# A change to a kernel

A Trainium2 kernel in Tile for eight cores. Each change is traced through the code before it is run; then its result is given, and at the end why.

## The inputs

From the reference program:

~~~python
D_MODEL = 1024
BATCH = 1
SEQ = 1024
DEPTH = 1
HEAD_DIM = 64
MIX_WIDTH = D_MODEL
A_HEADS = (MIX_WIDTH // 2) // HEAD_DIM
A_KV_HEADS = 2
A_GROUP = A_HEADS // A_KV_HEADS
B_HEADS = (MIX_WIDTH // 2) // HEAD_DIM
WINDOW = 128
BLOCK = 128
D_FF = 4 * D_MODEL
EPS = 1e-6
A_Q_W = A_HEADS * HEAD_DIM
A_KV_W = A_KV_HEADS * HEAD_DIM
B_W = B_HEADS * HEAD_DIM
IN_SPLITS = tuple(np.cumsum([A_Q_W, A_KV_W, A_KV_W, B_W, B_W, B_W]).tolist())
IN_WIDTH = A_Q_W + 2 * A_KV_W + 3 * B_W + B_HEADS
kernel_name = "hybrid_swa_sinks_fox_sqrelu"
_drawn_inputs = setup_float32
def setup_float32(seed: int = 0) -> dict:
    key = jax.random.key(0)
    ks = jax.random.split(key, 14)
    f32 = jnp.float32
    x = jax.random.normal(ks[0], (BATCH, SEQ, D_MODEL), f32)
    attn_norm_g = 1.0 + 0.02 * jax.random.normal(ks[1], (D_MODEL,), f32)
    w_in = jax.random.normal(ks[2], (D_MODEL, IN_WIDTH), f32) * D_MODEL ** -0.5
    b_forget = 2.0 + 0.5 * jax.random.normal(ks[3], (B_HEADS,), f32)
    q_norm_a = 1.0 + 0.02 * jax.random.normal(ks[4], (HEAD_DIM,), f32)
    k_norm_a = 1.0 + 0.02 * jax.random.normal(ks[5], (HEAD_DIM,), f32)
    sink_logits = 0.5 * jax.random.normal(ks[6], (A_HEADS,), f32)
    q_norm_b = 1.0 + 0.02 * jax.random.normal(ks[7], (HEAD_DIM,), f32)
    k_norm_b = 1.0 + 0.02 * jax.random.normal(ks[8], (HEAD_DIM,), f32)
    w_out = jax.random.normal(ks[9], (MIX_WIDTH, D_MODEL), f32) * MIX_WIDTH ** -0.5
    mlp_norm_g = 1.0 + 0.02 * jax.random.normal(ks[10], (D_MODEL,), f32)
    w_up = jax.random.normal(ks[11], (D_MODEL, D_FF), f32) * D_MODEL ** -0.5
    w_down = jax.random.normal(ks[12], (D_FF, D_MODEL), f32) * D_FF ** -0.5
    return {"x": x, "attn_norm_g": attn_norm_g, "w_in": w_in, "b_forget": b_forget,
            "q_norm_a": q_norm_a, "k_norm_a": k_norm_a, "sink_logits": sink_logits,
            "q_norm_b": q_norm_b, "k_norm_b": k_norm_b, "w_out": w_out,
            "mlp_norm_g": mlp_norm_g, "w_up": w_up, "w_down": w_down}
def setup_float32(seed=0):
    import zlib
    import numpy as np
    out = dict(_drawn_inputs(seed))
    spreads = {}
    factors = {'attn_norm_g': 4.898,
     'q_norm_a': 8.0,
     'k_norm_a': 8.0,
     'q_norm_b': 8.0,
     'k_norm_b': 8.0,
     'mlp_norm_g': 8.97,
     'sink_logits': 8.0}
    for name, (base, spread) in spreads.items():
        noise = np.random.default_rng([zlib.crc32(name.encode()), seed]).standard_normal(out[name].shape)
        drawn = base * np.exp(spread * noise) if base else spread * noise
        out[name] = __import__('jax').numpy.asarray(drawn.astype(out[name].dtype))
    for name, factor in factors.items():
        out[name] = (out[name] * factor).astype(out[name].dtype)
    return out
def setup_inputs():
    return {k: jnp.asarray(v).astype(jnp.bfloat16) for k, v in setup_float32(0).items()}
~~~

## The kernel

This version passes the check below.

~~~python
import ml_dtypes
import numpy as np
import concourse.bass as bass
import concourse.tile as tile
from concourse import mybir
from concourse.kernels.custom_comms.operand import DstId, get_peer_info, remote_transfer
from concourse.libnrt import PhysicalAddress, logical_to_physical_core_id
F32 = mybir.dt.float32
BF = mybir.dt.bfloat16
FP = mybir.dt.float16
ALU = mybir.AluOpType
ACT = mybir.ActivationFunctionType
AX = mybir.AxisListType
P = 128
NB = 8
GROUPS = [list(range(8))]
TG = [(0, 3), (3, 8)]
NEG = -1.0e30
EPS = 1e-6
MANUAL = {mybir.EngineType.PE, mybir.EngineType.Activation, mybir.EngineType.DVE, mybir.EngineType.Pool}
def input_shard_spec():
    return {}
def core_on_chip(arm, r):
    lg = arm.logical - arm.logical % 8 + r
    return PhysicalAddress.from_phys(logical_to_physical_core_id(lg, arm.node_id_4), node_id=arm.node_id_4)
def split_mask(mask):
    bits = [1 << b for b in range(16) if mask >> b & 1]
    n = len(bits) // 8
    return [sum(bits[g * n : (g + 1) * n]) for g in range(8)]
def tables():
    q = np.arange(P)[:, None]
    k = np.arange(P)[None, :]
    ident = np.eye(P, dtype=np.float32)
    causal = np.where(k <= q, 0.0, NEG).astype(np.float32)
    tri = (q <= k).astype(np.float32)
    ones = np.ones((P, P), np.float32)
    cst = np.concatenate([ident, causal, causal.T, tri, ones], 1)
    ab = np.zeros((8, P, 4 * P), np.float32)
    for h in range(8):
        s = 2.0 ** -(h + 1)
        diag = np.where(k <= q, -s * (q - k), NEG)
        prev = np.where(k > q, -s * (q + P - k), NEG)
        ab[h] = np.concatenate([prev, diag, prev.T, diag.T], 1)
    return cst.astype(ml_dtypes.bfloat16), ab.astype(ml_dtypes.bfloat16)
def kernel(tc, ins, outs):
    nc = tc.nc
    pid_s = nc.sync.partition_id()
    pid_g = nc.gpsimd.partition_id()
    pid_a = nc.scalar.partition_id()
    cst_np, ab_np = tables()
    cst_d = nc.inline_tensor(cst_np, name="cst_tab")
    ab_d = nc.inline_tensor(ab_np, name="ab_tab")
    x = ins["x"][0]
    w_in = ins["w_in"].rearrange("(c p) e -> p c e", p=P)
    w_out = ins["w_out"]
    w_up = ins["w_up"].rearrange("(c p) e -> p c e", p=P)
    w_down = ins["w_down"].rearrange("(c p) e -> p c e", p=P)
    out = outs[0][0]
    nc.scalar.preload_act_table_set("natural_log_exp_and_others")
    from contextlib import ExitStack
    with ExitStack() as st:
        cp = st.enter_context(tc.sbuf_pool(name="const", bufs=1))
        wp = st.enter_context(tc.sbuf_pool(name="wts", bufs=1))
        sp = st.enter_context(tc.sbuf_pool(name="work", bufs=2))
        ps = st.enter_context(tc.psum_pool(name="ps", bufs=1))
        xlo = wp.tile([P, 4, 1024], BF, name="xlo", tag="xlo")
        xhi = wp.tile([P, 4, 1024], BF, name="xhi", tag="wd1_2")
        xT = [(xlo if i < 4 else xhi)[:, i % 4, :].rearrange("p (c t) -> p c t", c=8) for i in range(NB)]
        x0 = cp.tile([P, 1024], BF, name="x0")
        cst = cp.tile([P, 5 * P], BF, name="cst")
        wraw = wp.tile([P, 8, 512], BF, name="wraw", tag="wd1_3")
        g1r = cp.tile([8, P], BF, name="g1r")
        nc.sync.dma_start(out=x0[:], in_=x[0:P, :])
        nc.scalar.dma_start(out=cst[:, 0:P], in_=cst_d[:, 0:P])
        nc.scalar.dma_start(out=g1r[:], in_=ins["attn_norm_g"].rearrange("(c p) -> c p", p=P))
        wslot = wraw[:, :, 0:384].rearrange("p c (g u e) -> p c g u e", g=3, u=2)
        def wload(eng, pid, c0, g, u):
            col = (768 + 512 * g + pid * 64) if u == 0 else (pid * 64 if g == 0 else 384 + 128 * g + (pid // 4) * 64)
            cs = slice(c0, c0 + 4)
            eng.dma_start(out=wslot[:, cs, g, u, :], in_=w_in[:, cs, bass.ds(col, 64)])
        for c0, g in ((0, 0), (0, 1), (4, 0), (4, 1), (4, 2)):
            wload(nc.sync, pid_s, c0, g, 0)
        for c0, g in ((0, 0), (0, 1), (4, 0), (4, 1)):
            wload(nc.scalar, pid_a, c0, g, 1)
        wload(nc.gpsimd, pid_g, 0, 2, 0)
        wload(nc.gpsimd, pid_g, 0, 2, 1)
        nc.gpsimd.dma_start(out=wraw[:, :, 384:385], in_=w_in[:, :, bass.ds(2304 + pid_g, 1)])
        wload(nc.gpsimd, pid_g, 4, 2, 1)
        nc.sync.dma_start_transpose(out=xT[1], in_=x[P : 2 * P, :])
        sb = cp.tile([P, 2], BF, name="sb")
        for o, n in enumerate(("sink_logits", "b_forget")):
            nc.sync.dma_start(
                out=sb[:, o : o + 1],
                in_=ins[n][bass.ds(pid_s, 1)].rearrange("(o f) -> o f", o=1).broadcast_to([P, 1]),
            )
        gq = cp.tile([P, 4, 64], BF, name="gq")
        for o, n in enumerate(("q_norm_b", "q_norm_a", "k_norm_b", "k_norm_a")):
            nc.gpsimd.dma_start(
                out=gq[:, o, :], in_=ins[n].rearrange("(o f) -> o f", o=1).broadcast_to([P, 64])
            )
        nc.sync.dma_start_transpose(out=xT[2], in_=x[2 * P : 3 * P, :])
        nc.sync.dma_start(out=cst[:, P:], in_=cst_d[:, P:])
        abm = cp.tile([P, 4 * P], BF, name="abm")
        nc.sync.dma_start(out=abm[:], in_=ab_d[bass.ds(pid_s, 1), :, :].rearrange("o p f -> (o p) f"))
        for i in range(3, NB):
            nc.sync.dma_start_transpose(out=xT[i], in_=x[i * P : (i + 1) * P, :])
        g2 = cp.tile([P, 8], BF, name="g2")
        nc.sync.dma_start(out=g2[:], in_=ins["mlp_norm_g"].rearrange("(c p) -> p c", p=P))
        xown = cp.tile([P, 1024], BF, name="xown")
        nc.sync.dma_start(
            out=xown[:],
            in_=x.rearrange("(i r a) d -> r i a d", i=8, r=8)[bass.ds(pid_s, 1)].rearrange("o i a d -> (o i) a d"),
        )
        wo = wp.tile([P, 8, 1024], BF, name="wo")
        for j in range(4):
            for z in range(2):
                nc.sync.dma_start(
                    out=wo[64 * z : 64 * z + 64, 2 * j : 2 * j + 2, :],
                    in_=w_out[z * 512 + j * 128 : z * 512 + (j + 1) * 128, :].rearrange("(r p) e -> p r e", p=64),
                )
        wu = [wp.tile([P, 8, 512], BF, name=f"wu{j}", tag=f"wu{j}") for j in range(8)]
        for j in range(8):
            n = 2 if j < 3 else 1
            for c in range(0, 8, n):
                nc.sync.dma_start(
                    out=wu[j][:, c : c + n, :], in_=w_up[:, c : c + n, j * 512 : (j + 1) * 512]
                )
        wd = [[wp.tile([P, 8, 512], BF, name=f"wd{h}_{j}", tag=f"wd{h}_{j}") for j in range(4)] for h in range(2)]
        for h in range(2):
            for j in range(4):
                for c in range(8):
                    nc.sync.dma_start(
                        out=wd[h][j][:, c : c + 1, :],
                        in_=w_down[:, j * 8 + c : j * 8 + c + 1, h * 512 : (h + 1) * 512],
                    )
        man = tc.manual_schedule(engines=MANUAL)
        st.enter_context(man)
        epsb = cp.tile([P, 1], F32, name="epsb")
        nc.vector.memset(epsb[:], EPS)
        onesb = cp.tile([P, 1], BF, name="onesb")
        nc.vector.memset(onesb[:], 1.0)
        qkT = cp.tile([P, 4, 1024], FP, name="qkT")
        vab = cp.tile([P, NB, 2, 65], BF, name="vab")
        nc.vector.memset(vab[:, :, :, 64:65], 1.0)
        tsrc = [cp.tile([P, 4, P], FP, name=f"tsrc{i}") for i in range(3)]
        maug = [cp.tile([P, 2, P], FP, name=f"maug{i}") for i in range(2)]
        es = [cp.tile([P, 2], F32, name=f"es{i}") for i in range(2)]
        for i in range(3):
            nc.vector.memset(tsrc[i][:], 0.0)
            nc.vector.memset(tsrc[i][:, 2:4, 64:65], 64.0)
            nc.vector.memset(tsrc[i][:, 0:1, 65:67], 64.0)
        for i in range(2):
            nc.vector.memset(maug[i][:], 0.0)
            nc.vector.memset(es[i][:], 0.0)
        spsum = cp.tile([P, 1], F32, name="spsum")
        nc.vector.memset(spsum[:], 0.0)
        idb = cst[:, 0:P]
        idf = cp.tile([P, P], FP, name="idf")
        nc.vector.tensor_copy(idf[:], idb)
        g1f = cp.tile([P, 8], F32, name="g1f")
        g1p = ps.tile([P, 8], BF, name="g1p", tag="tq")
        nc.tensor.transpose(g1p[:], g1r[:], idb[0:8, 0:8])
        nc.vector.tensor_copy(g1f[:], g1p[:])
        win = cp.tile([P, 8, 385], FP, name="win", tag="win")
        def scale_win(cs):
            for c in cs:
                if c % 4 < 3:
                    nc.vector.tensor_scalar(
                        out=win[:, c, :], in0=wraw[:, c, 0:385], scalar1=g1f[:, c : c + 1], scalar2=None, op0=ALU.mult
                    )
                else:
                    nc.scalar.activation(
                        out=win[:, c, :], in_=wraw[:, c, 0:385], func=ACT.Copy, scale=g1f[:, c : c + 1]
                    )
        recv = [cp.tile([16 * (b - a), 8, P], BF, name=f"recv{g}") for g, (a, b) in enumerate(TG)]
        S = {}
        R = {}
        def T0():
            tp = ps.tile([P, 8, P], BF, name="tp", tag="tp")
            for c in range(8):
                nc.tensor.transpose(tp[:, c, :], x0[:, c * P : (c + 1) * P], idb)
            warm = ps.tile([P, 4, P], BF, name="warm", tag="tq")
            for k in range(40):
                nc.tensor.transpose(warm[:, k % 4, :], idb, idb)
            nc.vector.tensor_copy(xT[0], tp[:])
        def Tsq(i):
            R["sqx", i] = sqx = sp.tile([P, 8, P], BF, name="sqx", bufs=3)
            (nc.vector if i < 4 else nc.gpsimd).tensor_tensor(out=sqx[:], in0=xT[i], in1=xT[i], op=ALU.mult)
        def J1(i):
            S[i] = {}
            pj = ps.tile([P, 512], F32, name="pj", tag="tp" if i % 2 else "pj")
            S[i]["pj"] = pj
            for c in range(6):
                nc.tensor.matmul(pj[:, 0:385], xT[i][:, c, :], win[:, c, :], start=(c == 0), stop=False)
        def J2(i):
            sqx, pj = R["sqx", i], S[i]["pj"]
            for c in range(6, 8):
                nc.tensor.matmul(pj[:, 0:385], xT[i][:, c, :], win[:, c, :], start=False, stop=(c == 7))
            for c in range(8):
                nc.tensor.matmul(pj[:, 385:386], sqx[:, c, :], onesb[:], start=(c == 0), stop=(c == 7))
        def N1(i):
            b = S[i]
            b["pjs"] = pj = sp.tile([P, 386], F32, name="pjs")
            nc.scalar.copy(pj[:], b["pj"][:, 0:386])
        def N1b(i):
            b = S[i]
            pj = b["pjs"]
            b["r"] = r = sp.tile([P, 1], F32, name="r")
            nc.scalar.activation(out=r[:], in_=pj[:, 385:386], func=ACT.Ln, scale=1.0 / 1024, bias=epsb[:])
            b["sq"] = sq = sp.tile([P, 256], F32, name="sq", bufs=1)
            nc.scalar.activation(out=sq[:], in_=pj[:, 0:256], func=ACT.Square)
            nc.scalar.activation(out=r[:], in_=r[:], func=ACT.Exp, scale=-0.5)
            b["pg"] = pg = sp.tile([P, 256], F32, name="pg", bufs=1)
            nc.gpsimd.tensor_tensor(out=pg[:], in0=pj[:, 0:256], in1=gain[:], op=ALU.mult)
            if i < 4 or i == 7:
                VB(i)
        def VB(i):
            nc.gpsimd.tensor_scalar(
                out=vab[:, i, :, 0:64], in0=S[i]["pjs"][:, 256:384].rearrange("p (g d) -> p g d", g=2),
                scalar1=S[i]["r"][:], scalar2=None, op0=ALU.mult,
            )
        def A1(i):
            b = S[i]
            b["z"] = z = sp.tile([P, 1], F32, name="z")
            nc.scalar.activation(
                out=z[:], in_=b["pjs"][:, 384:385], func=ACT.Identity, scale=b["r"][:], bias=R["sbf"][:, 1:2]
            )
            yield
            b["a"] = a = sp.tile([P, 1], F32, name="a")
            nc.scalar.activation(out=a[:], in_=z[:], func=ACT.Abs)
            yield
            nc.scalar.activation(out=a[:], in_=a[:], func=ACT.Exp, scale=-1.0)
            yield
            nc.scalar.activation(out=a[:], in_=a[:], func=ACT.Ln, bias=1.0)
        def N2(i):
            b = S[i]
            pj = b["pjs"]
            b["v"] = v = sp.tile([P, 1], F32, name="v")
            nc.vector.tensor_scalar(
                out=v[:], in0=pj[:, 385:386], scalar1=64 * EPS / 1024, scalar2=64 * EPS * EPS,
                op0=ALU.mult, op1=ALU.add,
            )
            yield
            b["rs"] = rs = sp.tile([P, 4], F32, name="rs")
            nc.vector.tensor_reduce(
                out=rs[:], in_=b["sq"][:].rearrange("p (g d) -> p g d", g=4), axis=AX.X, op=ALU.add
            )
        def N3(i):
            b = S[i]
            rs = b["rs"]
            nc.scalar.activation(out=rs[:], in_=rs[:], func=ACT.Ln, bias=b["v"][:])
            nc.scalar.activation(out=rs[:], in_=rs[:], func=ACT.Exp, scale=-0.5)
        def TS(i):
            b = S[i]
            rs = b["rs"]
            nc.vector.tensor_tensor(
                out=tsrc[i % 3][:, :, 0:64],
                in0=b["pg"][:].rearrange("p (g d) -> p g d", g=4),
                in1=rs[:].unsqueeze(2).broadcast_to([P, 4, 64]),
                op=ALU.mult,
            )
        def N5(i):
            b = S[i]
            spl = sp.tile([P, 1], F32, name="spl")
            nc.vector.scalar_tensor_tensor(
                out=spl[:], in0=b["z"][:], scalar=0.0, in1=b["a"][:], op0=ALU.min, op1=ALU.subtract
            )
            yield
            hl = R["hl", i]
            nc.vector.tensor_copy(hl[:, 0:1], spl[:])
            yield
            nc.vector.tensor_tensor(out=hl[:, 1:2], in0=spl[:], in1=hl[:, 0:1], op=ALU.subtract)
            R["spl"] = spl
        def H(i):
            if i < NB - 1:
                spl = R["spl"]
                nc.gpsimd.tensor_tensor(out=spsum[:], in0=spsum[:], in1=spl[:], op=ALU.add)
                R["hl", i + 1] = h2 = sp.tile([P, 4], FP, name="hl", bufs=3)
                nc.gpsimd.tensor_copy(h2[:, 2:3], spsum[:])
                nc.gpsimd.tensor_tensor(out=h2[:, 3:4], in0=spsum[:], in1=h2[:, 2:3], op=ALU.subtract)
        def C(i, own=True):
            hl = R["hl", i]
            R["c1"] = c1 = S[i]["pj"][:, 400:401] if own else R["acc"][:, 130:131]
            nc.tensor.matmul(c1, tri, hl[:, 0:1], start=True, stop=False)
            nc.tensor.matmul(c1, tri, hl[:, 1:2], start=False, stop=(i == 0))
            if i > 0:
                nc.tensor.matmul(c1, ones, hl[:, 2:3], start=False, stop=False)
                nc.tensor.matmul(c1, ones, hl[:, 3:4], start=False, stop=True)
        def CE(i):
            c1 = R["c1"]
            ts = tsrc[i % 3]
            nc.vector.tensor_scalar(
                out=ts[:, 2, 65:66], in0=c1, scalar1=-1.0 / 64, scalar2=None, op0=ALU.mult
            )
            yield
            nc.vector.scalar_tensor_tensor(
                out=ts[:, 2, 66:67], in0=c1, scalar=-1.0 / 64, in1=ts[:, 2, 65:66], op0=ALU.mult, op1=ALU.subtract
            )
        def Q(i):
            ts = tsrc[i % 3]
            S[i]["tq"] = tq = ps.tile([P, 4, P], FP, name="tq", tag="tq")
            for s in range(4):
                nc.tensor.transpose(tq[:, s, :], ts[:, s, :], idf[:])
        def QE(i):
            nc.vector.tensor_copy(qkT[0:67, :, i * P : (i + 1) * P], S[i]["tq"][0:67, :, :])
        def chunks(i):
            lo = 0 if i > 0 else 1
            blks = [("A", s) for s in range(lo, 2)] + [("B", j) for j in range(i + 1)]
            return [blks[a : a + 4] for a in range(0, len(blks), 4)], lo
        def S1(i):
            t0 = slice(i * P, (i + 1) * P)
            chs, lo = chunks(i)
            S[i]["s1"] = []
            for ci, ch in enumerate(chs):
                s = ps.tile([P, 512], F32, name="s", tag="s", bufs=4)
                nA = sum(1 for t, _ in ch if t == "A")
                bl = [j for t, j in ch if t == "B"]
                if nA:
                    a0 = (i - 1 + lo) * P
                    nc.tensor.matmul(s[:, 0 : nA * P], idb, abm[:, lo * P : 2 * P], start=True, stop=False)
                    nc.tensor.matmul(
                        s[:, 0 : nA * P], qkT[0:67, 1, t0], qkT[0:67, 3, a0 : (i + 1) * P], start=False, stop=True
                    )
                if bl:
                    b0, b1 = bl[0], bl[-1]
                    has_d = b1 == i
                    nc.tensor.matmul(
                        s[:, nA * P : (nA + len(bl)) * P], qkT[0:67, 0, t0], qkT[0:67, 2, b0 * P : (b1 + 1) * P],
                        start=True, stop=not has_d,
                    )
                    if has_d:
                        e = nA + len(bl)
                        nc.tensor.matmul(
                            s[:, (e - 1) * P : e * P], idb, cmask[:, 0:P], start=False, stop=True
                        )
                S[i]["s1"].append((s, nA, len(bl)))
        def MAX(i):
            S[i]["mx"] = mx = sp.tile([P, 4], F32, name="mx")
            nb = 0
            for s, nA, nB in S[i]["s1"]:
                if nA == nB:
                    nc.vector.reduce_max(
                        mx[:, 0:2], s[:, 0 : (nA + nB) * P].rearrange("p (g f) -> p g f", g=2), axis=AX.X
                    )
                    nb += 1
                else:
                    if nA:
                        nc.vector.reduce_max(mx[:, 0:1], s[:, 0 : nA * P], axis=AX.X)
                    if nB:
                        nb += 1
                        nc.vector.reduce_max(mx[:, nb : nb + 1], s[:, nA * P : (nA + nB) * P], axis=AX.X)
                S[i]["nb"] = nb
                yield
        def MX(i):
            mx, nb = S[i]["mx"], S[i]["nb"]
            mg = maug[i % 2]
            if nb > 1:
                nc.vector.reduce_max(mx[:, 1:2], mx[:, 1 : nb + 1], axis=AX.X)
            yield
            nc.vector.tensor_scalar(
                out=mg[:, 1, 64:65], in0=mx[:, 0:1], scalar1=R["sbf"][:, 0:1], scalar2=-1.0 / 64, op0=ALU.max, op1=ALU.mult
            )
            yield
            nc.vector.tensor_scalar(
                out=mg[:, 0, 64:65], in0=mx[:, 1:2], scalar1=-1.0 / 64, scalar2=None, op0=ALU.mult
            )
        def ES(i):
            nc.scalar.activation(
                out=es[i % 2][:, 0:1], in_=maug[i % 2][:, 1, 64:65], func=ACT.Exp, scale=64.0, bias=R["sbf"][:, 0:1]
            )
        def M(i, tag="s", bufs=4):
            tm = ps.tile([P, 2, P], FP, name="tm", tag=tag, bufs=bufs)
            for s in range(2):
                nc.tensor.transpose(tm[:, s, :], maug[i % 2][:, s, :], idf[:])
            nc.scalar.copy(qkT[64:65, 0:2, i * P : (i + 1) * P], tm[64:65, :, :])
        def S2(i):
            t0 = slice(i * P, (i + 1) * P)
            chs, lo = chunks(i)
            S[i]["p"] = {}
            S[i]["s2"] = []
            for ci, ch in enumerate(chs):
                if i == 5 and ci == 1:
                    s = ps.tile([P, 4, P], F32, name="s2", tag="acc")
                else:
                    s = ps.tile([P, 4, P], F32, name="s2", tag="s", bufs=4)
                for b, (t, j) in enumerate(ch):
                    if t == "A":
                        kb = i - 1 + j
                        nc.tensor.matmul(
                            s[:, b, :], idb, abm[:, (2 + j) * P : (3 + j) * P], start=True, stop=False
                        )
                        nc.tensor.matmul(
                            s[:, b, :], qkT[0:67, 3, kb * P : (kb + 1) * P], qkT[0:67, 1, t0], start=False, stop=True
                        )
                    else:
                        nc.tensor.matmul(
                            s[:, b, :], qkT[0:67, 2, j * P : (j + 1) * P], qkT[0:67, 0, t0], start=True, stop=(j < i)
                        )
                        if j == i:
                            nc.tensor.matmul(s[:, b, :], idb, cmask[:, P : 2 * P], start=False, stop=True)
                S[i]["s2"].append((s, ch))
        def EXs(i):
            for ci in range(len(S[i]["s2"])):
                EX(i, ci)
                yield
        def EX(i, ci):
            s, ch = S[i]["s2"][ci]
            p = sp.tile([P, 4, P], BF, name="p", bufs=5)
            nc.scalar.activation(out=p[:, 0 : len(ch), :], in_=s[:, 0 : len(ch), :], func=ACT.Exp)
            for b, tj in enumerate(ch):
                S[i]["p"][tj] = p[:, b, :]
        def PV(i):
            lo = 0 if i > 0 else 1
            pt = S[i]["p"]
            S[i]["acc"] = acc = R["acc"][:, 0:130].rearrange("p (g d) -> p g d", g=2)
            for s in range(lo, 2):
                nc.tensor.matmul(acc[:, 0, :], pt["A", s], vab[:, i - 1 + s, 1, :], start=(s == lo), stop=(s == 1))
            for j in range(i + 1):
                nc.tensor.matmul(acc[:, 1, :], pt["B", j], vab[:, j, 0, :], start=(j == 0), stop=(j == i))
        def PN(i):
            acc = S[i]["acc"]
            den = sp.tile([P, 2], F32, name="den")
            nc.vector.tensor_tensor(out=den[:], in0=acc[:, :, 64], in1=es[i % 2][:], op=ALU.add)
            yield
            nc.vector.reciprocal(den[:], den[:])
            yield
            mix = sp.tile([P, 2, 64], BF, name="mix")
            nc.vector.tensor_tensor(
                out=mix[:], in0=acc[:, :, 0:64], in1=den[:].unsqueeze(2).broadcast_to([P, 2, 64]), op=ALU.mult
            )
            S[i] = dict(mix=mix)
        def OPT(g):
            n = 16 * (TG[g][1] - TG[g][0])
            rT = ps.tile([P, 8, n], BF, name="rT", tag="tq")
            for r in range(8):
                nc.tensor.transpose(rT[:, r, :], recv[g][:, r, :], idb[0:n, 0:n])
            mT = sp.tile([P, 8, n], BF, name=f"mT{g}", tag="mT")
            yield
            if g == 0:
                nc.scalar.copy(mT[:], rT[:])
            else:
                nc.vector.tensor_copy(mT[:], rT[:])
            R["mT", g] = mT
            yield
        def OP(g, z, parts, tag, bufs=1, evac=True, mid=False):
            mT = R["mT", g]
            hs = slice(TG[g][0] * 16, TG[g][1] * 16)
            nt = hs.stop - hs.start
            n = 8 // parts
            po = ps.tile([P, n, nt], F32, name="po", tag=tag, bufs=bufs)
            cs = slice(z * n, z * n + n)
            for c in range(n):
                w = slice((z * n + c) * P, (z * n + c + 1) * P)
                nc.tensor.matmul(po[:, c, :], xown[:, w], idb[:, hs], start=True, stop=False)
                for r in range(8):
                    nc.tensor.matmul(po[:, c, :], wo[:, r, w], mT[:, r, :], start=False, stop=(r == 7))
                if mid and 2 * c + 2 == n:
                    yield
            if not evac:
                yield
            nc.vector.tensor_tensor(
                out=R["hT"][:, cs, hs], in0=po[:], in1=R["g2f"][:, cs].unsqueeze(2).broadcast_to([P, n, nt]),
                op=ALU.mult,
            )
            yield
            nc.scalar.copy(R["x1T"][:, cs, hs], po[:])
            nc.scalar.activation(out=R["sqT"][:, cs, hs], in_=po[:], func=ACT.Square)
        def U(g, j, tag, pool=False, bufs=1):
            hs = slice(TG[g][0] * 16, TG[g][1] * 16)
            nt = hs.stop - hs.start
            pu = ps.tile([P, 4, nt], F32, name="pu", tag=tag, bufs=bufs)
            for f in range(4):
                for c in range(8):
                    nc.tensor.matmul(
                        pu[:, f, :], wu[j][:, c, f * P : (f + 1) * P], R["hT"][:, c, hs],
                        start=(c == 0), stop=(c == 7),
                    )
                if f < 3:
                    yield
            rl = sp.tile([P, 4, nt], F32, name="rl", tag="rl", bufs=2)
            nc.scalar.activation(out=rl[:], in_=pu[:], func=ACT.Relu)
            hd = R["hid"][:, j, :, hs]
            if pool:
                nc.gpsimd.tensor_tensor(out=hd, in0=rl[:], in1=rl[:], op=ALU.mult)
            else:
                nc.vector.scalar_tensor_tensor(
                    out=hd, in0=pu[:], scalar=0.0, in1=rl[:], op0=ALU.max, op1=ALU.mult
                )
            yield
        def X1a(h):
            if h == 0:
                R["xt"] = ps.tile([P, 8, P], BF, name="xt", tag="tq")
                R["ssp"] = ps.tile([P, 512], F32, name="ssp", tag="acc")
            for c in range(4 * h, 4 * h + 4):
                nc.tensor.transpose(R["xt"][:, c, :], R["x1T"][:, c, :], idb)
            for c in range(4 * h, 4 * h + 4):
                nc.tensor.matmul(R["ssp"][:, 0:1], R["sqT"][:, c, :], onesb[:], start=(c == 0), stop=(c == 7))
        def X1():
            R["tail"] = tail = wp.tile([P, 8, 1024], BF, name="tail", tag="wo")
            nc.vector.tensor_copy(tail[:, 0, :], R["xt"][:].rearrange("p c d -> p (c d)"))
            r2 = sp.tile([P, 1], F32, name="r2")
            nc.vector.tensor_scalar(
                out=r2[:], in0=R["ssp"][:, 0:1], scalar1=1.0 / 1024, scalar2=EPS, op0=ALU.mult, op1=ALU.add
            )
            nc.vector.reciprocal(r2[:], r2[:])
            R["r2"] = r2
        def send(i):
            mix = S[i]["mix"]
            g = next(k for k, (a, b) in enumerate(TG) if a <= i < b)
            a, b = TG[g]
            cc = R["cc"]
            incs[g] += cc.remote_dma_broadcast_einops(
                recv[g][16 * (i - a) : 16 * (i - a) + 16, :, :],
                mix[:].rearrange("p g d -> p (g d)"),
                remote_sem=cc.sems[g],
                rearrange="R (S a) f -> S a R f",
            )
        def arrive(g):
            cc = R["cc"]
            cc.wait_inc(cc.sems[g], incs[g], acquire=[recv[g][:]])
        def weave(*gens):
            gens = [g for g in gens if g is not None]
            while gens:
                gens = [g for g in gens if next(g, gens) is None]
        utags = ["tp", "pj", "tp", "tq", "pj", "s", "tp", "pj"]
        def U0(j):
            tag = utags[j] if j < 8 else utags[j % 2]
            return U(j // 8, j % 8, tag, pool=j < 3, bufs=4 if tag == "s" else 1)
        if True:
            with ExitStack() as est:
                incs = [0, 0]
                T0()
                Tsq(0)
                scale_win(range(8))
                cmask = cst[:, P : 3 * P]
                tro = cp.tile([P, 2 * P], FP, name="tro")
                tri = tro[:, 0:P]
                ones = tro[:, P : 2 * P]
                R["sbf"] = sbf = cp.tile([P, 2], F32, name="sbf")
                g2f = cp.tile([P, 8], F32, name="g2f")
                gain = cp.tile([P, 256], F32, name="gain")
                nc.gpsimd.memset(gain[:, 128:256], 1.0)
                nc.gpsimd.tensor_tensor(
                    out=gain[:, 0:128].rearrange("p (g d) -> p g d", g=2),
                    in0=gq[:, 0:2, :], in1=gq[:, 2:4, :], op=ALU.mult,
                )
                nc.gpsimd.tensor_scalar(
                    out=gain[:, 0:128], in0=gain[:, 0:128], scalar1=8.0, scalar2=None, op0=ALU.mult
                )
                def banks(tag="acc"):
                    R["acc"] = ps.tile([P, 512], F32, name="acc", tag=tag)
                def quarters():
                    for j in range(16):
                        yield from U0(j)
                fq = quarters()
                def fill(n):
                    for _ in range(n):
                        next(fq)
                R["hl", 0] = sp.tile([P, 4], FP, name="hl", bufs=3)
                ok = lambda i: 0 <= i < NB
                for s in range(NB):
                    if s == 4:
                        cc = R["cc"] = est.enter_context(
                            tc.collective(replica_groups=GROUPS, shared_outs=[r[:] for r in recv], sems=2)
                        )
                    if s == 2:
                        banks()
                        J1(s)
                        J2(s)
                        N3(1)
                        weave(N5(1))
                        H(1)
                    if ok(s - 2):
                        Q(s - 2)
                        QE(s - 2)
                    if s == 3:
                        Tsq(4)
                    if ok(s - 1) and s != 2:
                        N3(s - 1)
                    pn = 4 < s < 8
                    weave(N5(s - 1) if ok(s - 1) and s != 2 else None, PN(s - 5) if pn else None)
                    if pn:
                        send(s - 5)
                    if ok(s - 1) and s != 2:
                        H(s - 1)
                    if s > 4:
                        VB(s - 1)
                    if ok(s - 3):
                        ES(s - 3)
                    if ok(s - 1):
                        TS(s - 1)
                    if s != 2:
                        banks()
                        J1(s)
                        if s == 0:
                            Tsq(1)
                            nc.vector.tensor_copy(sbf[:], sb[:])
                            nc.vector.tensor_copy(tro[:], cst[:, 3 * P : 5 * P])
                        J2(s)
                    if 3 < s < NB - 1:
                        Tsq(s + 1)
                    if ok(s - 3):
                        M(s - 3)
                    if ok(s - 1):
                        C(s - 1, s > 3)
                        weave(CE(s - 1))
                    if 0 < s < 3:
                        Tsq(s + 1)
                    N1(s)
                    N1b(s)
                    if ok(s - 2):
                        S1(s - 2)
                        mx = MAX(s - 2)
                        if s == 7:
                            Q(6)
                            next(mx)
                            QE(6)
                        weave(mx)
                    if ok(s - 3):
                        S2(s - 3)
                    weave(EXs(s - 3) if ok(s - 3) else None, A1(s))
                    weave(MX(s - 2) if ok(s - 2) else None, N2(s))
                    if s == 4:
                        nc.vector.tensor_copy(g2f[:], g2[:])
                    if ok(s - 4):
                        PV(s - 4)
                mid = cp.tile([P, 3, 1024], BF, name="mid", tag="win")
                R["hT"] = mid[:, 0, :].rearrange("p (c t) -> p c t", c=8)
                R["x1T"] = mid[:, 1, :].rearrange("p (c t) -> p c t", c=8)
                R["sqT"] = mid[:, 2, :].rearrange("p (c t) -> p c t", c=8)
                R["hid"] = wp.tile([P, 8, 4, P], BF, name="hid", tag="xlo")
                R["g2f"] = g2f
                S1(6)
                arrive(0)
                op0 = OPT(0)
                next(op0)
                banks("pj")
                PV(4)
                N3(7)
                weave(N5(7), PN(3))
                send(3)
                M(5, "tp", 1)
                ES(5)
                next(op0)
                TS(7)
                C(7, False)
                weave(CE(7))
                m6 = MAX(6)
                next(m6)
                S2(5)
                weave(EXs(5))
                Q(7)
                QE(7)
                next(m6)
                oa = OP(0, 0, 2, "tp", evac=False)
                next(oa)
                weave(m6)
                S1(7)
                weave(MX(6))
                next(oa)
                ob = OP(0, 1, 2, "s", 4, evac=False, mid=True)
                next(ob)
                M(6, "tq", 1)
                next(ob)
                m7 = MAX(7)
                next(m7)
                banks("acc")
                PV(5)
                next(m7)
                S2(6)
                next(m7)
                weave(PN(4))
                send(4)
                weave(oa, EXs(6))
                ES(6)
                next(ob)
                weave(MX(7))
                fill(4)
                weave(PN(5))
                send(5)
                M(7, "tq", 1)
                ES(7)
                banks("acc")
                PV(6)
                fill(2)
                S2(7)
                weave(EXs(7), ob)
                weave(PN(6))
                send(6)
                fill(6)
                banks("acc")
                PV(7)
                weave(PN(7))
                send(7)
                arrive(1)
                fill(14)
                weave(OPT(1))
                fill(4)
                weave(OP(1, 0, 2, "s", 4))
                weave(OP(1, 1, 2, "s", 4))
                fill(2)
                X1a(0)
                for j in range(8):
                    fill(4)
                    if j == 1:
                        X1a(1)
                        X1()
            tail = R["tail"]
            every = [wp.tile([P, 2, 8, 256], BF, name=f"every{h}", tag=f"wu{h}") for h in range(2)]
            for e in every:
                nc.gpsimd.memset(e[:], 0.0)
            with tc.collective(replica_groups=GROUPS, shared_outs=[e[:] for e in every], sems=4) as c2:
                for q in range(4):
                    yq = tail[:, 1, q * 256 : (q + 1) * 256]
                    parts = [(0, 256)] if q < 3 else [(0, 128), (128, 256)]
                    for a, b in parts:
                        pd = ps.tile([P, 512], F32, name="pd", tag="s", bufs=4)
                        for fb in range(32):
                            nc.tensor.matmul(
                                pd[:, a:b],
                                R["hid"][:, fb // 4, fb % 4, :],
                                wd[q // 2][fb // 8][:, fb % 8, (q % 2) * 256 + a : (q % 2) * 256 + b],
                                start=(fb == 0), stop=(fb == 31),
                            )
                        nc.vector.scalar_tensor_tensor(
                            out=yq[:, a:b], in0=pd[:, a:b], scalar=R["r2"][:],
                            in1=tail[:, 0, q * 256 + a : q * 256 + b], op0=ALU.mult, op1=ALU.add,
                        )
                    ev = every[q // 2][:, q % 2]
                    for arm in tc.SwitchCoreId([mybir.EngineType.Pool]):
                        rank = arm.logical % 8
                        base = core_on_chip(arm, 0)
                        peer = get_peer_info(arm.pa, base)
                        masks = split_mask(peer.peer_dma_mask)
                        c2.remote_dma_fused([
                            remote_transfer(
                                dst_ids=[DstId(rid=peer.peer_routing_id, pnc=peer.peer_pid)],
                                dma_engine_mask=masks[i],
                                remote_sem=c2.sems[q].sem,
                                src=yq[16 * i : 16 * i + 16, :],
                                dst=ev[16 * rank : 16 * rank + 16, i, :],
                            )
                            for i in range(8)
                        ])
                        if rank == 0:
                            n = 0
                            for r in range(8):
                                n += bin(get_peer_info(core_on_chip(arm, r), base).peer_dma_mask).count("1")
                            c2.wait_inc(c2.sems[q], n, acquire=[ev])
        ov = out.rearrange("(i p) d -> p i d", i=8)
        for q in range(4):
            nc.sync.dma_start(out=ov[:, :, q * 256 : (q + 1) * 256], in_=every[q // 2][:, q % 2])
~~~

## The check

Each version is built for the chip and then run in the instruction-level simulator with its race detector on. The run must end, and the outputs must be finite and agree with the reference within bounds. A version can fail by a data race, a semaphore race, a deadlock, NaN or inf, wrong values, a read of memory that it has not written, or a refusal by the build. The simulator fills memory that was never written with NaN and refuses most reads of bytes that still belong to an earlier tile. Tile gives a tile its slot at its first write; tiles of one tag take their slots in the order in which the code first writes them, while other ready work may be reordered; a deadlock over slots is found when the kernel is built.

## Change 1, to the kernel above

~~~diff
--- before.py
+++ after.py
@@ -66,6 +66,7 @@
         xlo = wp.tile([P, 4, 1024], BF, name="xlo", tag="xlo")
         xhi = wp.tile([P, 4, 1024], BF, name="xhi", tag="wd1_2")
         xT = [(xlo if i < 4 else xhi)[:, i % 4, :].rearrange("p (c t) -> p c t", c=8) for i in range(NB)]
+        sqs = [wp.tile([P, 4, 1024], BF, name=f"sqs{k}", tag=f"wd1_{k}") for k in range(2)]
         x0 = cp.tile([P, 1024], BF, name="x0")
         cst = cp.tile([P, 5 * P], BF, name="cst")
         wraw = wp.tile([P, 8, 512], BF, name="wraw", tag="wd1_3")
@@ -126,13 +127,14 @@
                     out=wu[j][:, c : c + n, :], in_=w_up[:, c : c + n, j * 512 : (j + 1) * 512]
                 )
         wd = [[wp.tile([P, 8, 512], BF, name=f"wd{h}_{j}", tag=f"wd{h}_{j}") for j in range(4)] for h in range(2)]
-        for h in range(2):
+        def load_wd(h):
             for j in range(4):
                 for c in range(8):
                     nc.sync.dma_start(
                         out=wd[h][j][:, c : c + 1, :],
                         in_=w_down[:, j * 8 + c : j * 8 + c + 1, h * 512 : (h + 1) * 512],
                     )
+        load_wd(0)
         man = tc.manual_schedule(engines=MANUAL)
         st.enter_context(man)
         epsb = cp.tile([P, 1], F32, name="epsb")
@@ -184,8 +186,8 @@
                 nc.tensor.transpose(warm[:, k % 4, :], idb, idb)
             nc.vector.tensor_copy(xT[0], tp[:])
         def Tsq(i):
-            R["sqx", i] = sqx = sp.tile([P, 8, P], BF, name="sqx", bufs=3)
-            (nc.vector if i < 4 else nc.gpsimd).tensor_tensor(out=sqx[:], in0=xT[i], in1=xT[i], op=ALU.mult)
+            R["sqx", i] = sqx = sqs[i // 4][:, i % 4, :].rearrange("p (c t) -> p c t", c=8)
+            (nc.vector if i < 6 else nc.gpsimd).tensor_tensor(out=sqx, in0=xT[i], in1=xT[i], op=ALU.mult)
         def J1(i):
             S[i] = {}
             pj = ps.tile([P, 512], F32, name="pj", tag="tp" if i % 2 else "pj")
@@ -573,8 +575,8 @@
                     if ok(s - 2):
                         Q(s - 2)
                         QE(s - 2)
-                    if s == 3:
-                        Tsq(4)
+                    if 3 <= s < 5:
+                        Tsq(s + 3)
                     if ok(s - 1) and s != 2:
                         N3(s - 1)
                     pn = 4 < s < 8
@@ -597,15 +599,15 @@
                             nc.vector.tensor_copy(sbf[:], sb[:])
                             nc.vector.tensor_copy(tro[:], cst[:, 3 * P : 5 * P])
                         J2(s)
-                    if 3 < s < NB - 1:
-                        Tsq(s + 1)
                     if ok(s - 3):
                         M(s - 3)
                     if ok(s - 1):
                         C(s - 1, s > 3)
                         weave(CE(s - 1))
-                    if 0 < s < 3:
-                        Tsq(s + 1)
+                    if s == 1:
+                        Tsq(3)
+                    if s == 2:
+                        Tsq(5)
                     N1(s)
                     N1b(s)
                     if ok(s - 2):
@@ -620,10 +622,15 @@
                         S2(s - 3)
                     weave(EXs(s - 3) if ok(s - 3) else None, A1(s))
                     weave(MX(s - 2) if ok(s - 2) else None, N2(s))
+                    if s == 0:
+                        Tsq(2)
+                    if s == 1:
+                        Tsq(4)
                     if s == 4:
                         nc.vector.tensor_copy(g2f[:], g2[:])
                     if ok(s - 4):
                         PV(s - 4)
+                load_wd(1)
                 mid = cp.tile([P, 3, 1024], BF, name="mid", tag="win")
                 R["hT"] = mid[:, 0, :].rearrange("p (c t) -> p c t", c=8)
                 R["x1T"] = mid[:, 1, :].rearrange("p (c t) -> p c t", c=8)
~~~

### Trace

1. The hunks, in the diff's order.
   - Two tiles `sqs[0]`, `sqs[1]` are added in pool `wp`, shape [128, 4, 1024] bf16, tags `wd1_0` and `wd1_1`.
   - The `w_down` loads become `load_wd(h)`; only `load_wd(0)` stays in place.
   - `Tsq` writes a slice of `sqs` instead of a `sqx` tile from `sp` (bufs=3). The engine split moves from `i < 4` to `i < 6`.
   - The `Tsq(4)` at s == 3 becomes `Tsq(s + 3)` at s = 3, 4.
   - `Tsq(s + 1)` for s = 4..6 is removed. The call for s = 1, 2 becomes `Tsq(3)` at s == 1 and `Tsq(5)` at s == 2.
   - `Tsq(2)` is added at the end of s = 0 and `Tsq(4)` at the end of s = 1. `load_wd(1)` now follows the loop.

2. Slot sizes. `sqs[k]` takes 4·1024·2 = 8192 bytes per partition. `wd[1][k]` is [128, 8, 512] bf16, so 8·512·2 = 8192 bytes. The shared tags do not grow, and the three `sqx` buffers of 8·128·2 = 2048 bytes disappear. Space falls by 6144 bytes per partition, so there is no space question.

3. Indices. `sqs[i // 4][:, i % 4, :]` gives i = 0 slice 0 of `sqs[0]`, i = 3 slice 3 of `sqs[0]`, i = 4 slice 0 of `sqs[1]`, i = 7 slice 3 of `sqs[1]`. Each slice is 1024 elements, and the rearrange with c=8 yields [128, 8, 128], the shape of `xT[i]`. `J2` reads `sqx[:, c, :]` for c = 0..7, [128, 128] each, as the stationary operand against `onesb`. `out=sqx` receives an access pattern, just as `nc.vector.tensor_copy(xT[0], tp[:])` does. Eight disjoint slices mean no buffer rotates any more, so no later square can overwrite an unread one.

4. Is every square written before its `J2`? The calls by hand:
   - Before the loop: `Tsq(0)`, then `J2(0)` in s = 0.
   - s = 0: `Tsq(1)` between `J1(0)` and `J2(0)`, and `Tsq(2)` at the end.
   - s = 1: `J2(1)` reads square 1; afterwards come `Tsq(3)` and, at the end, `Tsq(4)`.
   - s = 2: `J2(2)` reads square 2, near the top; then `Tsq(5)`.
   - s = 3: `Tsq(6)` near the top, then `J2(3)` reads square 3.
   - s = 4: `Tsq(7)`, then `J2(4)` reads square 4.
   - s = 5, 6, 7: squares 5, 6 and 7 are read, all written in earlier trips.

   Each of 0..7 is written exactly once, ahead of its read in code order. The condition `3 <= s < 5` covers only 6 and 7, so none is missing or doubled. `R["sqx", i]` is therefore set before each lookup.

5. Are the sources of the earlier squares there? `Tsq(4)` reads `xT[4]`, slice 0 of `xhi`, written by `dma_start_transpose` on sync. Those transposes are traced before any compute, and `xhi` is the first tile of tag `wd1_2`. The read follows the write of the same tile, so the completion wait is drawn. DVE may stall there in its fixed order, but the sync transposes wait on nothing that DVE produces. Hence no cycle arises, only possible lost time.

6. Engines. Squares 4 and 5 move to DVE: a `tensor_tensor` with one SBUF source used twice, both inputs starting at partition 0 and the output in SBUF. The Trainium skill, on the Vector engine, places its hang condition on two SBUF inputs in different start quadrants; here they coincide. Squares 6 and 7 stay on GpSimd, SBUF only, so its lack of PSUM access does not matter. The consumer is PE, which waits across engines on either producer.

7. Does the tag order break? For tag `wd1_0` the writes in code order are `Tsq(0)`..`Tsq(3)` to `sqs[0]`, then `load_wd(1)` to `wd[1][0]`. For `wd1_1` they are `Tsq(4)`..`Tsq(7)`, then `wd[1][1]`. Had `load_wd(1)` stayed at the top, `wd[1][0]` would have been first in line; the move puts it behind. The early `wp.tile` calls for `wd[1]` claim nothing, since a slot is given at the first write.

8. Could the load overwrite live squares? `sqs[0]` is last read by `J2(3)` and `sqs[1]` by `J2(7)`. The slot release depends on all accessors, and the first DMA into `wd[1][0]` waits for that release. `wd[1][2]` waits on `xhi`, whose last readers are `J2(7)` and `Tsq(7)`; `wd[1][3]` waits on `wraw`, last read by `scale_win`. All these readers precede `load_wd(1)` in the code.

9. Could sync block for ever? The queue holds `load_wd(0)`, the 32 DMAs of `load_wd(1)`, then the output DMAs. `load_wd(1)` waits on PE work through `J2(7)`. That PE work needs `xT`, `win`, the squares and, in PE's fixed order, what the earlier attention steps read, none of which a later sync DMA supplies. SP is not in `MANUAL`, so `MANUAL` imposes no fixed order on its queue. `wd[1]` is first read by q = 2 of the down projection, after the loop. No cycle forms.

10. The new place of the loads lies inside the collective entered at s == 4. Its `shared_outs` are only `recv`, and the loads touch `wd[1]` alone. They are plain copies; the Trainium skill's DMA page says that a transpose next to ordinary DMAs needs nothing, and the transposes against remote sends keep their code order. The collective's own builder lines are left out; nothing printed forbids a local DMA there.

11. PSUM. The groups in `J2` keep their order: columns 0:385 close at c == 7 with `stop`, then column 385 opens with `start`. The clear of the bank's bits lands after the first group has finished adding. The diff leaves every tag and flag alone. Values agree too: the same bf16 squares enter the same sum, whichever engine forms them.

12. Weighing. The riskiest new access is the DMA of `wd[1][1]` into the bytes of `sqs[1]` that `J2(7)` reads. It is closed by `load_wd(1)` standing after the loop, with the release depending on all accessors of `sqs[1]`. No fault was met; the remaining doubt is the loads' position inside the collective. The forecast is that the version passes.

Verdict before the run: it passes the check (chance of passing: 90 in 100).

### Result

The version passed the check.

## Why change 1 passed

A near version deadlocked:

~~~text
concourse.bass_interp.DeadlockException: Deadlock detected!
Tile sqs0_338 (needed by I-391, InstTensorTensor from kernel.py::189) is waiting for a slot of tag 'wd1_0' of pool 'wts' (bufs=1); all of that tag's slots are held by wd1_0_230.
Tile wd1_2_232 (needed by I-282, InstDMACopy from kernel.py::132) is waiting for a slot of tag 'wd1_2' (without tag= or offset=, a tile's tag is its name) of pool 'wts' (bufs=1); all of that tag's slots are held by xhi_114.
Tile wd1_3_233 (needed by I-290, InstDMACopy from kernel.py::132) is waiting for a slot of tag 'wd1_3' (without tag= or offset=, a tile's tag is its name) of pool 'wts' (bufs=1); all of that tag's slots are held by wraw_117.
[cut]
~~~

From that version to this one:

~~~diff
--- before.py
+++ after.py
@@ -67,4 +67,5 @@
         xhi = wp.tile([P, 4, 1024], BF, name="xhi", tag="wd1_2")
         xT = [(xlo if i < 4 else xhi)[:, i % 4, :].rearrange("p (c t) -> p c t", c=8) for i in range(NB)]
+        sqs = [wp.tile([P, 4, 1024], BF, name=f"sqs{k}", tag=f"wd1_{k}") for k in range(2)]
         x0 = cp.tile([P, 1024], BF, name="x0")
         cst = cp.tile([P, 5 * P], BF, name="cst")
@@ -127,5 +128,5 @@
                 )
         wd = [[wp.tile([P, 8, 512], BF, name=f"wd{h}_{j}", tag=f"wd{h}_{j}") for j in range(4)] for h in range(2)]
-        for h in range(2):
+        def load_wd(h):
             for j in range(4):
                 for c in range(8):
@@ -134,4 +135,5 @@
                         in_=w_down[:, j * 8 + c : j * 8 + c + 1, h * 512 : (h + 1) * 512],
                     )
+        load_wd(0)
         man = tc.manual_schedule(engines=MANUAL)
         st.enter_context(man)
@@ -176,5 +178,4 @@
         S = {}
         R = {}
-        sqs = [wp.tile([P, 4, 1024], BF, name=f"sqs{k}", tag=f"wd1_{k}") for k in range(2)]
         def T0():
             tp = ps.tile([P, 8, P], BF, name="tp", tag="tp")
@@ -630,4 +631,5 @@
                     if ok(s - 4):
                         PV(s - 4)
+                load_wd(1)
                 mid = cp.tile([P, 3, 1024], BF, name="mid", tag="win")
                 R["hT"] = mid[:, 0, :].rearrange("p (c t) -> p c t", c=8)
~~~

The version holds because the squares take the slots of `wd1_0` and `wd1_1` before `w_down`'s second half does. Tile gives a slot at the first write, and tiles of one tag are first written in code order; the check's text states this, and the near version's message agrees with it. The repair also moved the `sqs = [wp.tile(...)` line up, but by that rule a `wp.tile` call claims no slot, so the moved load is what counts.

The place that could most easily have broken is the load of `wd[1][0]` and `wd[1][1]`. In the near version `for h in range(2):` wrote all of `wd` before any compute was traced. So `wd1_0_230` held the only slot of `wd1_0`, and the `tensor_tensor` of `Tsq` (I-391, tile `sqs0_338`) waited for it. That slot would come free only after the down projection read `wd[1][0]`, which needs the whole attention part and hence the squares. The waits on `xhi_114` and `wraw_117` in the message are loads queued behind their earlier tenants; they likely hang because the compute that would release those tenants cannot advance.

Here `load_wd(0)` stays at the top and `load_wd(1)` follows the loop, after `Tsq(7)` and `J2(7)`. Its DMAs wait for `sqs`, `xhi` and `wraw`, whose readers all stand earlier in the code and need nothing from those loads. Each square 0 to 7 is written once, before its `J2`, so no unwritten bytes are read.

The trace in hindsight. The forecast was right. Step 7 decided it, naming what would happen had `load_wd(1)` stayed at the top; steps 8 and 9 closed the overwrite and the queue. Recounted: `sqs[k]` and `wd[1][k]` are 8192 bytes each, three `sqx` buffers 6144, the load 32 DMAs, and the eight `Tsq` calls match step 4. Step 10 rested on left-out collective builder lines; the pass settles that doubt for the build and the simulator, not for the chip, which was not run.

To carry over. When scratch tiles borrow the tags of later weights in a pool with bufs=1, check that every first write of the scratch precedes the weights' load in the code, and that the scratch's last reader needs nothing from that load.
